# Rescheduling the vector engine's weight-remainder split and bonus steps inside the inversion levels

A Trainium2 kernel in raw Bass, reviewed for correctness before it was run.

## The reference

~~~python
import jax, jax.numpy as jnp
from jax import lax
import numpy as np
D_MODEL = 1024
BATCH = 1
SEQ = 512
DEPTH = 1
CHUNK = 64
RWKV_HEADS = 16
RWKV_HEAD_DIM = 64
RWKV_DIM = RWKV_HEADS * RWKV_HEAD_DIM
DECAY_LORA = 64
ICL_LORA = 64
GATE_LORA = 128
RWKV_COLS = 3 * RWKV_DIM + DECAY_LORA + ICL_LORA + GATE_LORA
RWKV_SPLITS = (RWKV_DIM, 2 * RWKV_DIM, 3 * RWKV_DIM, 3 * RWKV_DIM + DECAY_LORA, 3 * RWKV_DIM + DECAY_LORA + ICL_LORA)
GN_EPS = 64e-5
ATT_HQ = 16
ATT_HKV = 4
ATT_GROUP = ATT_HQ // ATT_HKV
ATT_DH = 64
WINDOW = 128
WINDOW_CHUNKS = WINDOW // CHUNK
Q_COLS = ATT_HQ * ATT_DH
KV_COLS = ATT_HKV * ATT_DH
QKV_COLS = Q_COLS + 2 * KV_COLS
N_BRANCH = 2
GATE_COLS = N_BRANCH * D_MODEL
IN_COLS = RWKV_COLS + QKV_COLS + GATE_COLS
D_FF = 2816
CONV_WIDTH = 3
RMS_EPS = 1e-6
NEG_INF = -1e30
kernel_name = 'hybrid_rwkv7_swa_sink_convffn'
def rmsnorm(x, g):
    xf = x.astype(jnp.float32)
    y = xf * lax.rsqrt(jnp.mean(xf * xf, axis=-1, keepdims=True) + RMS_EPS)
    return (y * g.astype(jnp.float32)).astype(x.dtype)
def token_shift(z):
    return jnp.pad(z[:, :-1], ((0, 0), (1, 0), (0, 0)))
def rwkv7_time_mix(z, mu, w0, w2, a0, a2, g2, k_k, k_a, r_k, lnx_w, lnx_b):
    B, T, _ = z.shape
    f32 = jnp.float32
    z = z + (token_shift(z) - z) * mu
    r, k, v, zw, za, zg = jnp.split(z, RWKV_SPLITS, axis=-1)
    w_log = -jax.nn.softplus(-(w0 + jnp.tanh(zw) @ w2).astype(f32)) - 0.5
    decay = jnp.exp(-jnp.exp(w_log))
    a = jax.nn.sigmoid((a0 + za @ a2).astype(f32))
    g = jax.nn.sigmoid(zg) @ g2
    def heads(t):
        return t.reshape(B, T, RWKV_HEADS, RWKV_HEAD_DIM)
    kf = k.astype(f32)
    kk = heads(kf * k_k.astype(f32))
    kk = kk / jnp.maximum(jnp.sqrt(jnp.sum(kk * kk, axis=-1, keepdims=True)), 1e-12)
    k_mod = kf * (1.0 + (a - 1.0) * k_a.astype(f32))
    rh, wh, kh, vh, ah = heads(r.astype(f32)), heads(decay), heads(k_mod), heads(v.astype(f32)), heads(a)
    def tm(t):
        return jnp.swapaxes(t, 0, 1)
    def step(S, inp):
        r_t, w_t, k_t, v_t, aa_t, bb_t = inp
        sa = jnp.einsum('bhvk,bhk->bhv', S, aa_t)
        S = S * w_t[:, :, None, :] + sa[..., None] * bb_t[:, :, None, :] + v_t[..., None] * k_t[:, :, None, :]
        y_t = jnp.einsum('bhvk,bhk->bhv', S, r_t)
        return S, y_t
    S0 = jnp.zeros((B, RWKV_HEADS, RWKV_HEAD_DIM, RWKV_HEAD_DIM), f32)
    _, y = lax.scan(step, S0, (tm(rh), tm(wh), tm(kh), tm(vh), tm(-kk), tm(kk * ah)))
    y = tm(y)
    mean = jnp.mean(y, axis=-1, keepdims=True)
    var = jnp.mean(jnp.square(y - mean), axis=-1, keepdims=True)
    y = (y - mean) * lax.rsqrt(var + GN_EPS)
    y = y.reshape(B, T, RWKV_DIM) * lnx_w.astype(f32) + lnx_b.astype(f32)
    bonus = jnp.sum(rh * kh * r_k.astype(f32), axis=-1, keepdims=True) * vh
    y = (y + bonus.reshape(B, T, RWKV_DIM)) * g.astype(f32)
    return y.astype(z.dtype)
def window_sink_attention(q, k, v, sink):
    B, T, _ = q.shape
    f32 = jnp.float32
    n_chunks = T // CHUNK
    qb = q.reshape(B, n_chunks, CHUNK, ATT_HKV, ATT_GROUP, ATT_DH).astype(f32)
    kb = k.reshape(B, n_chunks, CHUNK, ATT_HKV, ATT_DH).astype(f32)
    vb = v.reshape(B, n_chunks, CHUNK, ATT_HKV, ATT_DH).astype(f32)
    pad = ((0, 0), (WINDOW_CHUNKS - 1, 0), (0, 0), (0, 0), (0, 0))
    kp = jnp.pad(kb, pad)
    vp = jnp.pad(vb, pad)
    keys = jnp.concatenate([kp[:, i:i + n_chunks] for i in range(WINDOW_CHUNKS)], axis=2)
    vals = jnp.concatenate([vp[:, i:i + n_chunks] for i in range(WINDOW_CHUNKS)], axis=2)
    key_chunk = (jnp.arange(n_chunks)[:, None] - (WINDOW_CHUNKS - 1)
                 + jnp.repeat(jnp.arange(WINDOW_CHUNKS), CHUNK)[None, :])
    valid = key_chunk >= 0
    s = jnp.einsum('bcqhgd,bckhd->bchgqk', qb, keys) * (ATT_DH ** -0.5)
    s = jnp.where(valid[None, :, None, None, None, :], s, NEG_INF)
    sink_logit = jnp.broadcast_to(sink.astype(f32).reshape(ATT_HKV, ATT_GROUP)[None, None, :, :, None, None],
                                  s.shape[:-1] + (1,))
    p = jax.nn.softmax(jnp.concatenate([s, sink_logit], axis=-1), axis=-1)[..., :-1]
    o = jnp.einsum('bchgqk,bckhd->bcqhgd', p, vals)
    return o.reshape(B, T, Q_COLS).astype(q.dtype)
def conv_ffn(h, w_up, conv_w, conv_b, w_down):
    T = h.shape[1]
    u = h @ w_up
    up = jnp.pad(u, ((0, 0), (CONV_WIDTH - 1, 0), (0, 0)))
    c = conv_b + sum(conv_w[i] * up[:, i:i + T] for i in range(CONV_WIDTH))
    gate, val = jnp.split(c, 2, axis=-1)
    return (jax.nn.silu(gate) * val) @ w_down
def setup_inputs(seed: int = 0) -> dict:
    key = jax.random.key(seed)
    ks = jax.random.split(key, 32)
    f32 = jnp.float32
    L = DEPTH
    def nrm(k, shape, scale):
        return jax.random.normal(k, shape, f32) * scale
    return {
        'x': nrm(ks[0], (BATCH, SEQ, D_MODEL), 1.0),
        'norm1_g': 1.0 + nrm(ks[1], (L, D_MODEL), 0.05),
        'w_in': nrm(ks[2], (L, D_MODEL, IN_COLS), D_MODEL ** -0.5),
        'rwkv_mu': jax.random.uniform(ks[3], (L, RWKV_COLS), f32),
        'w0': jax.random.uniform(ks[4], (L, RWKV_DIM), f32, -6.0, 0.0),
        'w2': nrm(ks[5], (L, DECAY_LORA, RWKV_DIM), 0.1),
        'a0': nrm(ks[6], (L, RWKV_DIM), 0.5),
        'a2': nrm(ks[7], (L, ICL_LORA, RWKV_DIM), ICL_LORA ** -0.5),
        'g2': nrm(ks[8], (L, GATE_LORA, RWKV_DIM), GATE_LORA ** -0.5),
        'k_k': 0.85 + nrm(ks[9], (L, RWKV_DIM), 0.05),
        'k_a': 1.0 + nrm(ks[10], (L, RWKV_DIM), 0.05),
        'r_k': nrm(ks[11], (L, RWKV_HEADS, RWKV_HEAD_DIM), 0.1),
        'lnx_w': 1.0 + nrm(ks[12], (L, RWKV_DIM), 0.05),
        'lnx_b': nrm(ks[13], (L, RWKV_DIM), 0.02),
        'b_qkv': nrm(ks[14], (L, QKV_COLS), 0.02),
        'attn_sink': nrm(ks[15], (L, ATT_HQ), 1.0),
        'gate_b': nrm(ks[16], (L, GATE_COLS), 0.1),
        'w_proj_a': nrm(ks[17], (L, RWKV_DIM, D_MODEL), RWKV_DIM ** -0.5),
        'w_proj_b': nrm(ks[18], (L, Q_COLS, D_MODEL), Q_COLS ** -0.5),
        'w_out': nrm(ks[19], (L, D_MODEL, D_MODEL), D_MODEL ** -0.5),
        'norm2_g': 1.0 + nrm(ks[20], (L, D_MODEL), 0.05),
        'w_up': nrm(ks[21], (L, D_MODEL, 2 * D_FF), D_MODEL ** -0.5),
        'conv_w': nrm(ks[22], (L, CONV_WIDTH, 2 * D_FF), CONV_WIDTH ** -0.5),
        'conv_b': nrm(ks[23], (L, 2 * D_FF), 0.02),
        'w_down': nrm(ks[24], (L, D_FF, D_MODEL), D_FF ** -0.5),
        'normf_g': 1.0 + nrm(ks[25], (D_MODEL,), 0.05),
    }
def reference(x, norm1_g, w_in, rwkv_mu, w0, w2, a0, a2, g2, k_k, k_a, r_k, lnx_w, lnx_b,
              b_qkv, attn_sink, gate_b, w_proj_a, w_proj_b, w_out, norm2_g, w_up, conv_w,
              conv_b, w_down, normf_g):
    for l in range(DEPTH):
        h = rmsnorm(x, norm1_g[l])
        z = h @ w_in[l]
        z_rwkv, z_qkv, z_gate = jnp.split(z, (RWKV_COLS, RWKV_COLS + QKV_COLS), axis=-1)
        z_qkv = z_qkv + b_qkv[l]
        q, k, v = jnp.split(z_qkv, (Q_COLS, Q_COLS + KV_COLS), axis=-1)
        gates = jax.nn.sigmoid(z_gate + gate_b[l])
        g_a, g_b = jnp.split(gates, N_BRANCH, axis=-1)
        y_a = rwkv7_time_mix(z_rwkv, rwkv_mu[l], w0[l], w2[l], a0[l], a2[l], g2[l],
                             k_k[l], k_a[l], r_k[l], lnx_w[l], lnx_b[l]) @ w_proj_a[l]
        y_b = window_sink_attention(q, k, v, attn_sink[l]) @ w_proj_b[l]
        x = x + (g_a * y_a + g_b * y_b) @ w_out[l]
        x = x + conv_ffn(rmsnorm(x, norm2_g[l]), w_up[l], conv_w[l], conv_b[l], w_down[l])
    return rmsnorm(x, normf_g)
_drawn_inputs = setup_inputs
def setup_inputs(seed=0):
    import zlib
    import numpy as np
    out = dict(_drawn_inputs(seed))
    spreads = {}
    factors = {'w2': 4.484,
     'k_k': 4.216,
     'k_a': 3.26,
     'lnx_w': 3.757,
     'lnx_b': 8.0,
     'b_qkv': 4.393,
     'attn_sink': 8.0,
     'gate_b': 4.425,
     'conv_b': 4.033}
    for name, (base, spread) in spreads.items():
        noise = np.random.default_rng([zlib.crc32(name.encode()), seed]).standard_normal(out[name].shape)
        drawn = base * np.exp(spread * noise) if base else spread * noise
        out[name] = __import__('jax').numpy.asarray(drawn.astype(out[name].dtype))
    for name, factor in factors.items():
        out[name] = (out[name] * factor).astype(out[name].dtype)
    return out
~~~

## The kernel before

This version passed the check below.

Parts that the change does not touch are left out, as marked.

~~~python
from contextlib import ExitStack, contextmanager
import numpy as np
import concourse.bass as bass
from concourse import mybir
F32 = mybir.dt.float32
F32R = mybir.dt.float32r
F16 = mybir.dt.float16
U32 = mybir.dt.uint32
ALU = mybir.AluOpType
ACT = mybir.ActivationFunctionType
AX = mybir.AxisListType.X
P = 128
T = 512
D = 1024
KT = D // P
NT = T // P
C = 128
HD = 64
PAIRS = 8
DFF = 2816
FT = DFF // P
RW = 3328
QKV = 1536
AC = 64
LEVELS = 7
CHUNK_TILE = (1, 3, 5, 7, 9, 11, 13, 15)
RKV_TILES = 17
FILL_BANK = (7, 4, 7)
SCORE_BANK = (0, 1, 2, 3, 4, 5, 0, 1)
WARM = 24
HALF_EXP = float(-0.5 * np.exp(-0.5))
NEG = -1e30
RAW, HL = 4, 2
N_AUX, N_QKV, N_RKV, N_GATE, N_PROJ, N_OUT, N_UP = 0, 2, 14, 38, 54, 70, 78
N_FILL = N_RKV + RKV_TILES
FILL_V = N_GATE - N_FILL
N_DOWN = N_UP + 2 * FT
N_END = N_DOWN + FT
RESIDENT = FT - 4
LAST_COLS = (slice(0, 512), slice(512, 768), slice(768, 1024))
SEAM = 640
PARAMS, N_PAR = {}, 0
# ... lines 43 to 47 left out
PAR_ROWS = (126, 88, 88)
# ... lines 49 to 65 left out
def build(nc, x, norm1_g, w_in, rwkv_mu, w0, w2, a0, a2, g2, k_k, k_a, r_k, lnx_w, lnx_b,
          b_qkv, attn_sink, gate_b, w_proj_a, w_proj_b, w_out, norm2_g, w_up, conv_w,
          conv_b, w_down, normf_g, out):
    with ExitStack() as ctx:
        def sb(name, shape, dt=F32):
            return ctx.enter_context(nc.sbuf_tensor(name, shape, dt))
        def sem(name):
            return ctx.enter_context(nc.semaphore(name))
# ... lines 74 to 107 left out
        K = 1024
# ... lines 109 to 121 left out
        XHL, ZR, QR, KVR = 0, 32 * K, 80 * K, 96 * K
        WR = KVR + 2 * 2 * (T + AC) * 4
# ... lines 124 to 143 left out
        PREP = WR + 15 * K + 128
# ... lines 145 to 208 left out
        gates = nc.dram_tensor("gates_scratch", (16, P, T), F32, kind="Internal").ap()
        attn = nc.dram_tensor("attn_scratch", (P, KT, T), F32, kind="Internal").ap()
        ps = [ctx.enter_context(nc.psum_tensor(f"ps{b}", [P, T], F32)) for b in range(8)]
# ... lines 212 to 583 left out
        def _(act):
            chain = Chain(act, act_chain)
            def split(n, b, hb, first=False):
                act.wait_ge(loaded[b], load_values(n, b))
                if not first:
                    act.wait_ge(slot_done, n - 1)
                act.activation(flat(whi[:, hb]), flat(raw[:, b]), ACT.Copy).then_inc(w_hi, 1)
# ... lines 591 to 706 left out
            def fill_out(t):
                n, bank = N_FILL + t, FILL_BANK[t % 3]
                if t < FILL_V:
                    keep(z[:, RKV_TILES + t, :], n, bank, RKV_TILES + t)
# ... lines 711 to 714 left out
                biased(gst[:, u, :], n, bank, ACT.Identity, par[:, og + g:og + g + 1])
            def weights(n):
                split(n, n % RAW, n % HL)
            def token_copies(n):
# ... lines 719 to 732 left out
            def invert(n, d, following):
# ... lines 734 to 739 left out
                for lv in range(LEVELS):
# ... lines 741 to 743 left out
                    if lv == 2:
                        act.activation(rkones[:, :], headones[:, :], ACT.Copy, scale=pcol("rk", n))\
                            .then_inc(rk_ready, 1)
                    if lv == 2 and following:
                        table(ACT.Tanh)
                    if lv == 3:
                        fill_out(3 * n)
                        weights(N_FILL + 3 * n + 2)
                    if lv == 5 and following:
                        key_norm_back(n + 1)
                    if lv == 6:
# ... lines 755 to 765 left out
            def rkv(t):
                n = N_RKV + t
                if t < RKV_TILES - 1:
                    weights(n + 2)
                keep(z[:, rkv_tile(t), :], n, t % 2, rkv_tile(t))
                if t == RKV_TILES - 1:
                    weights(n + 2)
            for u in range(4):
                n = N_QKV + 8 + u
# ... lines 775 to 819 left out
            token_copies(0)
            invert(0, None, True)
            for n in range(1, PAIRS):
                following = n < PAIRS - 1
                weights(N_FILL + 3 * n)
                if not following:
                    for i in range(3):
                        act.wait_ge(q_back[i], 16)
# ... lines 828 to 831 left out
                score_copy(n)
                weights(N_FILL + 3 * n + 1)
                token_copies(n)
                invert(n, n - 1, following)
            weights(N_PROJ + 1)
            for i in range(3):
                hi_part(yah, z, i)
# ... lines 839 to 846 left out
            act.activation(flat(gs[:, 0]), flat(gl[:, 0]), ACT.Sigmoid).then_inc(gate_ready, 1)
            weights(N_PROJ + 2)
            act.wait_ge(pair_done, PAIRS)
            act.activation(yah[:, 7, :], z[:, 7, :], ACT.Copy).then_inc(yh_ready, 1)
            def projections(i, first=False):
                for u in range(4):
                    n, m = i * 4 + N_PROJ + u, i * 2 + u // 2
                    if u % 2 == 0 and (u or not first):
                        act.wait_ge(gate_in[u // 2], i * 32 + 32)
                        act.activation(flat(gs[:, u // 2]), flat(gl[:, u // 2]), ACT.Sigmoid)\
                            .then_inc(gate_ready, 1)
                    if u or not first:
                        split(n + 2, u % RAW, u % 2)
                    if u % 2:
# ... lines 861 to 934 left out
        def _(dve):
# ... lines 936 to 942 left out
            for i, (lo, hi) in enumerate(((0, 2), (2, 3), (3, 4))):
# ... lines 944 to 946 left out
                for j in range(lo, hi):
                    dve.tensor_scalar(xt[:, j, :], xt[:, j, :], stat[:, 8 + j:9 + j], None,
                                      ALU.mult).then_inc(x_scaled, 1)
            split(0, 0, 0)
# ... lines 951 to 957 left out
            dve.wait_ge(par_ready, 1)
            dve.tensor_scalar(whalf[:, :], col["w0"], 0.5, None, ALU.mult)
            dve.tensor_scalar(ahalf[:, :], col["a0"], 0.5, None, ALU.mult)
            dve.tensor_scalar(omu[:, :], col["mu"], -1.0, 1.0, ALU.mult, ALU.add)\
                .then_inc(par_ready, 1)
            om = PARAMS["mu"][0]
            def shift(dst, n, bank, mt):
                dve.wait_ge(half_read, n + 1 if isinstance(n, int) and n < 2 else n - (N_RKV - 2) + 1)
                dve.scalar_tensor_tensor(dst[:, 1:T], ps[bank][:, 0:T - 1],
                                         par[:, bass.ds(mt + om, 1)], dst[:, 1:T], ALU.mult,
# ... lines 968 to 975 left out
            def maxima(c):
# ... lines 977 to 984 left out
                chain(dve.tensor_tensor(mx[:, :], mx[:, :], sink[:, :], ALU.max))
                dve.tensor_scalar(nmx[:, :], mx[:, :], -1.0, None, ALU.mult)
                dve.tensor_tensor(es[:, :], sink[:, :], mx[:, :], ALU.subtract)\
                    .then_inc(sc_ready, 1)
# ... lines 989 to 1059 left out
            def key_factors():
                dve.wait_ge(norm_ps, 1)
                sums = ps[2][:, P:2 * P].rearrange("p (j h) -> p j h", j=NT)[:, :, 0:2 * PAIRS]
                chain(dve.tensor_scalar(knorm[:, :, :], sums, 1e-12, None, ALU.max))
                chain(dve.reciprocal(knorm[:, :, :], knorm[:, :, :]))
            def key_norms(n):
                dve.tensor_copy(kqn[:, :].rearrange("p (j h v) -> p j h v", j=NT, h=2),
                                knorm[:, :, 2 * n:2 * n + 2].unsqueeze(3)
                                .to_broadcast([P, NT, 2, HD])).then_inc(kex_ready, 1)
            def deviations(d):
                dve.wait_ge(std_ps, d + 1)
                chain(dve.reciprocal(by_token(ystd[:, :]), by_token(ps[6][:, P:2 * P])))
                spread(ysq, ystd).then_inc(vex_ready, 1)
            def masked(n, f):
                j0, h = (f % 4) // 2 * 2, f % 2
                dst = (gb, gk)[f // 4][:, j0:j0 + 2, h, :]
                if n == 0:
                    dve.wait_ge(cleared, 1 + f // 4)
                dve.wait_ge(g_ps, n * 8 + f + 1)
                dve.memset(carrier[:, f:f + 1], 0.0)
                dve.copy_predicated(dst, causal[:, :].bitcast(U32).unsqueeze(1)
                                    .to_broadcast([P, 2, 2 * C]),
                                    ps[SCORE_BANK[f]][:, :].rearrange("p (j t) -> p j t", j=2))\
                    .then_inc(g_ready, 1)
            def add_bonus(d):
                dve.wait_ge(bonus_ps, d + 1)
                dst, bank = (tile(d + 8), 5) if d < PAIRS - 1 else (bp[:, :], 2)
                chain(dve.tensor_tensor(dst, tile(d + 16), ps[bank][:, :], ALU.mult))
            def scaled_output(d):
                dve.wait_ge(rstd_ps, d + 1)
                dve.wait_ge(y_scaled, d + 1)
                chain(dve.tensor_tensor(ysb[:, :], ysb[:, :], ps[6][:, :], ALU.mult))
            def with_bonus(d):
                product = tile(d + 8) if d < PAIRS - 1 else bp[:, :]
                chain(dve.scalar_tensor_tensor(ysb[:, :], ysb[:, :], pcol("lb", d), product,
                                               ALU.add, ALU.add))
            def gated(d, bank=5):
                dve.wait_ge(gmul_ps, d + 1)
                dve.tensor_tensor(tile(d), ysb[:, :], ps[bank][:, :], ALU.mult)\
                    .then_inc(pair_done, 1)
            def weights(n):
                split(n, n % RAW, n % HL)
            def weights_half(n, half):
                ks = slice(half * KT // 2, (half + 1) * KT // 2)
                if half == 0:
                    dve.wait_ge(w_hi, n + 1)
                last = dve.tensor_tensor(flat(wlo[:, n % HL, ks]), flat(raw[:, n % RAW, ks]),
                                         flat(whi[:, n % HL, ks]).bitcast(F32), ALU.subtract)
                last.then_inc((w_half, w_lo)[half], 1)
            def fill_low(t):
                if t < FILL_V:
                    shift(z[:, RKV_TILES + t, :], N_FILL + t, FILL_BANK[t % 3], RKV_TILES + t)
            def invert(n, d, following):
                dve.wait_ge(rk_product, n + 1)
                dve.wait_ge(n1_ready, n + 1)
                dve.tensor_tensor(xx[:, :, :, :].rearrange("p j h t -> p (j h) t"),
                                  n1[:, :, :, :].rearrange("p j h t -> p (j h) t"),
                                  first_level[:, :].unsqueeze(1).to_broadcast([P, 2 * NT, C]),
                                  ALU.mult).then_inc(x_start, 1)
                for lv in range(LEVELS):
                    for g in range(2):
                        dve.wait_ge(v_ps, n * (2 * LEVELS) + (2 * lv + g + 1))
                        vg = v1[:, 2 * g:2 * g + 2].rearrange("p j h t -> p (j h t)")
                        if lv == 0:
                            yg = yy[:, 2 * g:2 * g + 2].rearrange("p j h t -> p (j h) t")
                            mask = level_mask[:, 0, :].unsqueeze(1).to_broadcast([P, 4, C])
                            dve.tensor_tensor(yg, ps[2 * g][:, :].rearrange("p (u t) -> p u t", t=C),
                                              mask, ALU.mult).then_inc(y_start, 1)
                            continue
                        n_b, m = C >> (lv + 1), 1 << lv
                        mask = low_half(level_mask[:, lv, :], lv).unsqueeze(1)\
                            .to_broadcast([P, 4, n_b, m])
                        by_unit = [low_half(t, lv).rearrange("p (u x) c -> p u x c", u=4)
                                   for t in (vg, ps[2 * g][:, :])]
                        dve.tensor_tensor(by_unit[0], by_unit[1], mask, ALU.mult)\
                            .then_inc(v_ready, 1)
                    if lv:
                        for g in range(2):
                            yg = low_half(yy[:, 2 * g:2 * g + 2].rearrange("p j h t -> p (j h t)"),
                                          lv)
                            dve.wait_ge(y_ps, n * (2 * LEVELS - 2) + (2 * lv - 1 + g))
                            dve.tensor_tensor(yg, low_half(ps[2 * g][:, :], lv), yg, ALU.add)\
                                .then_inc(y_ready[g], 1)
                    if lv in (1, 2) and d is not None:
                        weights_half(N_FILL + 3 * n + 1, lv - 1)
                    if lv == 2 and d is not None:
                        add_bonus(d)
                    if lv == 3 and d is not None:
                        with_bonus(d)
                    if lv == 3:
                        if following:
                            key_norms(n + 1)
                        fill_low(3 * n)
                    if lv == 4:
                        weights(N_FILL + 3 * n + 2)
                    if lv == 5 and d is not None:
                        gated(d)
                    if lv == 6:
                        fill_low(3 * n + 1)
                if following:
                    decays(n + 1)
                dve.wait_ge(z_ps, 2 * (n * NT + 1))
                dve.tensor_copy(zp[:, :], ps[4][:, 0:P]).then_inc(z_ready, 1)
                for g in range(2):
                    dve.wait_ge(n_ps, n * 2 + g + 1)
                    dve.scalar_tensor_tensor(
                        xf[:, 2 * g:2 * g + 2].rearrange("p j h t -> p (j h t)"),
                        xx[:, 2 * g:2 * g + 2].rearrange("p j h t -> p (j h t)"), 2.0,
                        ps[2 * g][:, :], ALU.mult, ALU.add).then_inc(xf_ready, 1)
            def scan(d, pieces):
                def fill(*place):
                    for piece in pieces.get(place, ()):
                        piece()
                fill("first")
                for j in range(NT):
                    if j:
                        dve.wait_ge(z_ps, 2 * (d * NT + j + 1))
                        dve.tensor_copy(zp[:, :], ps[0][:, 0:P]).then_inc(z_ready, 1)
                        fill(j, "z")
                    dve.wait_ge(u_ps, 2 * (d * NT + j + 1))
                    dve.tensor_copy(up[:, j % 2, :], ps[5 - j % 2][:, 0:P]).then_inc(u_ready, 1)
                    fill(j, "u")
                    if j < NT - 1:
                        dve.wait_ge(s_ps, d * (NT - 1) + j + 1)
                        dve.scalar_tensor_tensor(stm[:, (j + 1) % 2, :], ps[4 + j % 2][:, 0:P],
                                                 carry[:, d % 2, j + 1:j + 2], headones[:, :],
                                                 ALU.mult, ALU.mult).then_inc(s_ready, 1)
                        fill(j, "s")
            def y_lo(t, i, order):
                dst, src, hi = ((yal, z, yah), (ybl, qb, ybh))[t]
                dve.wait_ge(yh_ready, order + 1)
                lo_part(flat(dst[:, 2 * i:2 * i + 2]), flat(src[:, 2 * i:2 * i + 2]),
                        flat(hi[:, 2 * i:2 * i + 2]), yl_ready, 1)
            def rkv(t):
                n = N_RKV + t
                weights(n + 2)
                shift(z[:, rkv_tile(t), :], n, t % 2, rkv_tile(t))
            prep = prepare(0)
            for u in range(4):
                if u == 3:
                    dve.wait_ge(misc_in, 16 * 11)
                    maxima(0)
                split(N_QKV + 8 + u + 2, u % RAW, u % 2)
            dve.wait_ge(ps_free, N_RKV)
            for t in range(RKV_TILES):
                if t == 0:
                    normalise(0)
                if t in CHUNK_TILE and t != CHUNK_TILE[-1]:
                    c = CHUNK_TILE.index(t) + 1
                    maxima(c)
                    normalise(c)
                if t - 1 in CHUNK_TILE:
                    c = CHUNK_TILE.index(t - 1)
                    dve.wait_ge(o_ps, 2 * c + 2)
                    dve.tensor_copy(q[:, :, c * AC:(c + 1) * AC],
                                    ps[7][:, :].rearrange("p (t s) -> p t s", s=AC))\
                        .then_inc(o_done, 1)
                if t == RKV_TILES - 2:
                    dve.wait_ge(consts, 3)
                    key_factors()
                    key_norms(0)
                    decays(0)
                if t < RKV_TILES - 1:
                    rkv(t)
            n = N_RKV + RKV_TILES - 1
            for piece in prep[:6]:
                piece()
            shift(z[:, RKV_TILES - 1, :], n, (RKV_TILES - 1) % 2, RKV_TILES - 1)
            for piece in prep[6:]:
                piece()
            weights(n + 2)
            for f in range(8):
                masked(0, f)
            value_tokens(0)
            invert(0, None, True)
            for n in range(1, PAIRS):
                key, rates, factor, modified, removed, a_tilde, r_tilde, b_hat, k_hat = prepare(n)
                scan(n - 1, {("first",): [key], (0, "u"): [rates], (0, "s"): [factor],
                             (1, "u"): [modified], (1, "s"): [removed], (2, "u"): [a_tilde],
                             (2, "s"): [r_tilde], (3, "z"): [b_hat], (3, "u"): [k_hat]})
                weights(N_FILL + 3 * n)
                fill_low(3 * n - 1)
                for f in range(6):
# ... lines 1243 to 1249 left out
            def y_lo_of(dst, src, hi, order):
                dve.wait_ge(yh_ready, order + 1)
                lo_part(dst, src, hi, yl_ready, 1)
            scan(PAIRS - 1, {("first",): [lambda: weights(N_PROJ + 1)],
                             (0, "u"): [lambda: add_bonus(PAIRS - 1)],
                             (0, "s"): [lambda: y_lo(0, 0, 3)],
                             (1, "u"): [lambda: y_lo(0, 1, 4)],
# ... lines 1257 to 1265 left out
            scaled_output(PAIRS - 1)
            with_bonus(PAIRS - 1)
            gated(PAIRS - 1, 3)
            weights(N_PROJ + 2)
            y_lo_of(yal[:, 7, :], z[:, 7, :], yah[:, 7, :], 8)
            def projections(i, first=False):
                for u in range(4):
                    n, m = i * 4 + N_PROJ + u, i * 2 + u // 2
                    if u or not first:
                        split(n + 2, u % RAW, u % 2)
                    dve.wait_ge(slot_done, n + 1)
                    if u % 2 == 0:
                        dve.wait_ge(gate_ready, m + 1)
                        dve.tensor_tensor(ta[:, u // 2, :], ps[7 if first and u == 0 else 0][:, :],
                                          gs[:, u // 2, 1, :],
                                          ALU.mult).then_inc(ps_free, 1)
# ... lines 1282 to 1390 left out
            dve.wait_ge(y_gained, 3)
            dve.tensor_scalar(flat(ot)[:, 0:SEAM], flat(ot)[:, 0:SEAM], stat[:, 8 + j:9 + j], None,
                              ALU.mult).then_inc(out_ready[0], 1)
        @block.tensor
        def _(pe):
            class Tile:
                def __init__(self, n, bank, hi, lo, free, half=None):
                    self.n, self.bank, self.hi, self.lo, self.free, self.k = n, bank, hi, lo, free, 0
                    self.half = half
                def __call__(self, count):
                    n, hb, o = self.n, self.n % HL, ps[self.bank][:, :]
                    for _ in range(count):
                        k = self.k
                        if k == 0 and self.half:
                            pe.wait_ge(w_half, self.half)
                        if k == (KT // 2 if self.half else 0):
# ... lines 1407 to 1416 left out
            class Split:
# ... lines 1418 to 1432 left out
                def low(self, k, last=False):
                    ins = pe.matmul(ps[self.bank][:, :], whi[:, self.hb, k, :], self.src[1][:, k, :],
                                    start=False, stop=last)
                    if last:
                        ins.then_inc(slot_done, 1)
            def product(n, hb, bank, hi, lo, kn=KT, first=True, last=True, tile_n=None, ready=None):
                pe.wait_ge(w_lo, n + 1)
                if first and tile_n is not None:
                    pe.wait_ge(ps_free, tile_n - 1)
                for k in range(kn):
                    if ready:
                        ready(k)
                    pe.matmul(ps[bank][:, :], whi[:, hb, k, :], hi(k), start=first and k == 0,
                              stop=False)
                    pe.matmul(ps[bank][:, :], whi[:, hb, k, :], lo(k), start=False, stop=False)
                    ins = pe.matmul(ps[bank][:, :], wlo[:, hb, k, :], hi(k), start=False,
                                    stop=last and k == kn - 1)
                ins.then_inc(slot_done, 1)
            pe.wait_ge(consts, 1)
# ... lines 1452 to 1551 left out
            def scores(n, d, fill):
                pe.wait_ge(ops_ready, n + 1)
                if n == 0:
                    pe.wait_ge(ps_free, N_FILL)
                for f in range(0, 8, 2):
                    src, j0 = (bp, kp)[f // 4], f % 4
                    if f == 6:
                        pe.wait_ge(g_ready, n * 8 + 2)
                    for j in range(j0, j0 + 2):
                        for h in range(2):
# ... lines 1562 to 1566 left out
                            if j > j0:
                                ins.then_inc(g_ps, 1)
                if d is not None:
                    norm_var(d)
                fill("scores")
                if d is not None:
                    turned_var(d)
                pe.wait_ge(g_ready, n * 8 + 3)
                turned(2, z[:, n + 16, :]).then_inc(tok_ps, 1)
                pe.wait_ge(g_ready, n * 8 + 4)
                turned(3, bp).then_inc(tok_ps, 1)
                if d is not None:
                    deviations(d)
                fill("centred")
                pe.wait_ge(g_ready, n * 8 + 8)
                turned(1, kp).then_inc(tok_ps, 1)
                if d is not None:
                    bonus(d)
            def invert(n, d, following, fill):
# ... lines 1586 to 1598 left out
                for lv in range(LEVELS):
                    if lv == 4 and d is not None:
                        gate(d)
                    if lv == 5 and following:
                        key_norms(n + 1)
                    if lv == 0:
                        fill("tokens")
                    for g in range(2):
# ... lines 1607 to 1622 left out
                        if lv > 1:
                            if lv == 2 and g == 0:
                                pe.wait_ge(tok_ready, n * 2 + 2)
                            transposed(g, lv - 1).then_inc(x_ps, 1)
# ... lines 1627 to 1629 left out
                    for g in range(2):
# ... lines 1631 to 1640 left out
                        ins.then_inc(y_ps, 1)
                    if lv == 6 and following:
                        if d is not None:
                            pe.wait_ge(pair_done, n)
                        pe.wait_ge(kqn_ready, n + 2)
# ... lines 1646 to 1648 left out
                for g in range(2):
# ... lines 1650 to 1656 left out
                    ins.then_inc(r_ps, 1)
                pe.wait_ge(ps_free, N_FILL + 3 * n + 2)
                for h in range(2):
                    hs = slice(h * HD, (h + 1) * HD)
# ... lines 1661 to 1668 left out
                        ins = pe.matmul(ps[2 * g][:, u * C:(u + 1) * C], v1[:, j, h, :],
                                        xx[:, j, h, :], start=True, stop=True)
                    ins.then_inc(n_ps, 1)
                fill("inverse")
            def scan(d, fill):
                heads = [slice(h * HD, (h + 1) * HD) for h in range(2)]
                def output(j, parts):
                    yb = ps[6][:, j * C:(j + 1) * C]
                    for part in parts:
                        for hs, h in zip(heads, range(2)):
                            lhs, rhs = {"v": (vp[:, j, hs], gk[:, j, h, C:2 * C]),
                                        "s": (stm[:, j % 2, hs], ar[:, 1 - d % 2, j, C:2 * C]),
                                        "u": (up[:, j % 2, hs], gb[:, j, h, C:2 * C])}[part]
                            ins = pe.matmul(yb[hs, :], lhs, rhs, start=part == "v", stop=part == "u")
                            if j == NT - 1 and part == "u":
                                ins.then_inc(out_ps, 1)
                zb = ps[0][:, 0:P]
                def chunk_values(j, h):
                    pe.matmul(zb[:, heads[h]], gk[:, j, h, 0:C], vp[:, j, heads[h]], start=h == 0,
                              stop=False)
                for j in range(NT):
                    sb_, ub = ps[4 + j % 2][:, 0:P], ps[5 - j % 2][:, 0:P]
                    if j:
                        fill((j, "state"))
                        pe.wait_ge(s_ready, d * (NT - 1) + j)
                        pe.matmul(zb, ar[:, 1 - d % 2, j, 0:C], stm[:, j % 2, :], start=False,
                                  stop=True).then_inc(z_ps, 2)
                        output(j - 1, "vu" if j == 1 else "vsu")
                    pe.wait_ge(z_ready, d * NT + j + 1)
                    for h, hs in enumerate(heads):
                        pe.matmul(ub[:, hs], xf[:, j, h, :], zp[:, hs], start=True, stop=True)\
                            .then_inc(u_ps, 1)
                    if j < NT - 1:
                        if j:
                            pe.matmul(sb_, ident[:, :], stm[:, j % 2, :], start=True, stop=False)
                        pe.matmul(sb_, ktok[:, j, :], vp[:, j, :], start=j == 0, stop=False)
                        chunk_values(j + 1, 0)
                        if j == 0:
                            chunk_values(1, 1)
                    else:
                        fill("output")
                    pe.wait_ge(u_ready, d * NT + j + 1)
                    if j < NT - 1:
                        pe.matmul(sb_, btok[:, j, :], up[:, j % 2, :], start=False, stop=True)\
                            .then_inc(s_ps, 1)
                        if j:
                            chunk_values(j + 1, 1)
                    else:
                        output(j, "vsu")
            SLOT_A = {"scores": 1, "centred": 1, "tokens": 1, (0, "masks"): 2, (1, "masks"): 1,
                      (1, "update"): 1, (2, "masks"): 1}
            SLOT_C = {(2, "update"): 1, (3, "masks"): 1, (4, "masks"): 2, (5, "masks"): 2,
                      (5, "update"): 1, (6, "masks"): 1}
            SLOT_B = {"remainder": 2, "inverse": 2, (1, "state"): 1, (2, "state"): 1,
                      (3, "state"): 1, "output": 1}
            FILL = {**SLOT_A, **SLOT_C, **SLOT_B}
            FILL_FIRST = {"scores": 1, "centred": 1, "tokens": 1, (0, "masks"): 1, (1, "masks"): 1,
                          (1, "update"): 1, (2, "update"): 1, (3, "masks"): 1, (4, "masks"): 1,
                          (4, "update"): 1, (5, "masks"): 1, (5, "update"): 1, (6, "masks"): 1,
                          (6, "update"): 1, "remainder": 1, "inverse": 2}
            SCAN_FIRST = {(1, "state"): 1}
            FILL_LAST = {"tokens": 1, (0, "masks"): 2, (1, "masks"): 1, (1, "update"): 1,
                         (2, "masks"): 1, (2, "update"): 1, (3, "masks"): 1, (4, "masks"): 2,
                         (4, "update"): 1, (5, "masks"): 1, (5, "update"): 1, (6, "masks"): 1,
                         (6, "update"): 1, "remainder": 1, "inverse": 2}
            class Filler:
                def __init__(self):
                    self.t = -1
                    self.following()
                def following(self):
                    self.t += 1
                    t = self.t
                    if t < 23:
                        free = N_FILL + (t, t - 2, t - 1)[t % 3] if t else N_FILL - 2
                        self.tile = Tile(N_FILL + t, FILL_BANK[t % 3], xs(xh), xs(xl), free,
                                         t // 3 if t % 3 == 1 else None)
                    else:
                        self.tile = None
                def __call__(self, count):
                    for _ in range(count):
                        if self.tile and self.tile.k == KT:
                            self.following()
                        if self.tile:
                            self.tile(1)
                        else:
                            tb.high(3)
            tb = Split(N_PROJ, 7, ybh, ybl, (1, 1, 2, 2, 3, 3, 7, 7), N_PROJ - 1)
            tta = Split(N_PROJ + 1, 1, yah, yal, (4, 4, 5, 5, 6, 6, 8, 9), N_PROJ)
            filler = Filler()
            def by(table):
                return lambda place: filler(table.get(place, 0))
            for t in range(RKV_TILES):
                n = N_RKV + t
                if t == 1:
                    values(0)
                if t in CHUNK_TILE:
                    c = CHUNK_TILE.index(t)
                    pe.wait_ge(probs_ready, c + 1)
                    for u in range(8):
                        ins = pe.transpose(ps[5 + u // 4][:, (u % 4) * P:(u % 4 + 1) * P],
                                           sc[:, u, :], ident[:, :])
                    ins.then_inc(pt_ps, 1)
                    if c < 7:
                        attention_scores(c + 1)
                if t - 1 in CHUNK_TILE:
                    c = CHUNK_TILE.index(t - 1)
                    if c:
                        pe.wait_ge(o_done, c)
                    pe.wait_ge(vtok_ready, c + 1)
                    for u in range(8):
                        if u % 4 == 0:
                            pe.wait_ge(pt_ready, c * 2 + u // 4 + 1)
                        g, ii, half = u // 4, (u // 2) % 2, u % 2
                        o = 4 * g + 2 * ii
                        hs = slice(half * HD, (half + 1) * HD)
                        ins = pe.matmul(ps[7][hs, o * AC:(o + 2) * AC], vtok[:, g, half, :],
                                        pt[:, u, :], start=True, stop=True)
                        if u >= 6:
                            ins.then_inc(o_ps, 1)
                    if c < 7:
                        values(c + 1)
                if t == RKV_TILES - 2:
                    pe.wait_ge(consts, 3)
                    pe.wait_ge(misc_in, 16 * 11)
                    pe.wait_ge(vtok_ready, 8)
                    key_sums()
                    small_products(0, (3, 4))
                if t == RKV_TILES - 1:
                    key_norms(0, 2)
                product(n, t % 2, t % 2, xs(xh), xs(xl), tile_n=n,
                        ready=(lambda k: turned_sums() if k == 4 else None)
                        if t == RKV_TILES - 2 else None)
            pe.wait_ge(o_done, 8)
            filler(6)
            scores(0, None, by(FILL_FIRST))
            invert(0, None, True, by(FILL_FIRST))
            for n in range(1, PAIRS):
                pe.wait_ge(xf_ready, n * 2)
                pe.wait_ge(kqn_ready, n + 1)
                pe.wait_ge(tanh_ready, n * 2 + 2)
                scan(n - 1, by(FILL if n > 1 else SCAN_FIRST))
                scores(n, n - 1, by(FILL))
                invert(n, n - 1, n < PAIRS - 1, by(FILL if n < PAIRS - 1 else FILL_LAST))
            assert filler.t == 23 and tb.m == 12
            pe.wait_ge(xf_ready, 2 * PAIRS)
            bonus(PAIRS - 1, 2)
            gate(PAIRS - 1, 3)
            scan(PAIRS - 1, lambda place: tta.high(3))
            tb.high(4)
            tta.high(1)
            norm_var(PAIRS - 1)
# ... lines 1820 to 1854 left out
            for m in range(KT):
                n, u = N_OUT + m, m % 4
                def step(k):
                    if m == 0:
                        pe.wait_ge(ml_ready, k + 1)
                    if k == 1:
# ... lines 1861 to 1864 left out
                        ins.then_inc(res_ps, 1)
                    if k == 4 and m >= 2:
                        turn_x1(m - 2)
                product(n, u % 2, u % 2, xs(mh), xs(ml), tile_n=n, ready=step)
# ... lines 1869 to 1905 left out
            for u in range(RESIDENT):
                pe.wait_ge(w_lo, N_DOWN + u + 1)
                pe.wait_ge(hl_ready, u + 1)
                for j in (1, 2, 3, 0):
                    if u == 0 and j == 0:
                        pe.wait_ge(ps_free, N_DOWN)
                    ins = down(u, j, (0, 1), False)
# ... lines 1913 to 1920 left out
_INS = ["x", "norm1_g", "w_in", "rwkv_mu", "w0", "w2", "a0", "a2", "g2", "k_k", "k_a", "r_k",
        "lnx_w", "lnx_b", "b_qkv", "attn_sink", "gate_b", "w_proj_a", "w_proj_b", "w_out",
        "norm2_g", "w_up", "conv_w", "conv_b", "w_down", "normf_g"]
def kernel(**inputs):
# ... lines 1925 to 1928 left out
    for name in _INS:
        a = np.ascontiguousarray(inputs[name])
        arrays[f"in_{name}"] = a
        args.append(nc.dram_tensor(f"in_{name}", a.shape, mybir.dt.from_np(a.dtype),
                                   kind="ExternalInput").ap())
    args.append(nc.dram_tensor("out", (1, T, D), F32, kind="ExternalOutput").ap())
# ... lines 1935 to 1937 left out
~~~

## The change

The change spreads the vector engine's side work more evenly over the seven inversion levels. The low part of the third fill tile of each pair after the first is now computed in two halves, at levels 4 and 5, in gaps where the engine would otherwise wait for the level's second product. The bonus product and its addition each move one level later to make room. The tensor engine's threshold on `w_half` is renumbered because two tiles per pair after the first now count on that semaphore.

~~~diff
--- before.py
+++ after.py
@@ -1132,8 +1132,10 @@
                         by_unit = [low_half(t, lv).rearrange("p (u x) c -> p u x c", u=4)
                                    for t in (vg, ps[2 * g][:, :])]
                         dve.tensor_tensor(by_unit[0], by_unit[1], mask, ALU.mult)\
                             .then_inc(v_ready, 1)
+                    if lv in (4, 5) and d is not None:
+                        weights_half(N_FILL + 3 * n + 2, lv - 4)
                     if lv:
                         for g in range(2):
                             yg = low_half(yy[:, 2 * g:2 * g + 2].rearrange("p j h t -> p (j h t)"),
                                           lv)
@@ -1141,18 +1143,19 @@
                             dve.tensor_tensor(yg, low_half(ps[2 * g][:, :], lv), yg, ALU.add)\
                                 .then_inc(y_ready[g], 1)
                     if lv in (1, 2) and d is not None:
                         weights_half(N_FILL + 3 * n + 1, lv - 1)
-                    if lv == 2 and d is not None:
-                        add_bonus(d)
-                    if lv == 3 and d is not None:
-                        with_bonus(d)
                     if lv == 3:
+                        if d is not None:
+                            add_bonus(d)
                         if following:
                             key_norms(n + 1)
                         fill_low(3 * n)
                     if lv == 4:
-                        weights(N_FILL + 3 * n + 2)
+                        if d is None:
+                            weights(N_FILL + 2)
+                        else:
+                            with_bonus(d)
                     if lv == 5 and d is not None:
                         gated(d)
                     if lv == 6:
                         fill_low(3 * n + 1)
@@ -1740,9 +1743,9 @@
                     t = self.t
                     if t < 23:
                         free = N_FILL + (t, t - 2, t - 1)[t % 3] if t else N_FILL - 2
                         self.tile = Tile(N_FILL + t, FILL_BANK[t % 3], xs(xh), xs(xl), free,
-                                         t // 3 if t % 3 == 1 else None)
+                                         2 * (t // 3) - 1 if t % 3 == 1 and t > 1 else None)
                     else:
                         self.tile = None
                 def __call__(self, count):
                     for _ in range(count):
~~~

## The check

The check is the build for the chip, then a run in the instruction-level simulator with its race detector on. The run must end, and the outputs must be finite and agree with the reference within bounds. The ways it can end:

A. it passes
B. a data race: two accesses to the same memory (SBUF, PSUM or DRAM) that nothing orders, a PSUM bank conflict among them
C. a semaphore race: a wait that different increments can meet, or an increment or clear that is not ordered with a wait and can change what the wait sees
D. deadlock or hang: instructions wait on each other for ever, whether the build finds the cycle, the simulator stops, or the run times out
E. NaN or inf turns up in an output or on the way
F. wrong values: finite, but they differ from the reference by more than the check allows
G. a read of memory that was never written or still holds another tile's data, or an access out of bounds
H. the build refuses the kernel: no space, an operand or instruction that the hardware rules do not allow, or a check of the builder such as low-precision accumulation
I. the chip stops the program with an error

## The review, before the run

**Counts on `w_half`.** The vector engine now increments it twice for each n from 1 to 7. Tile 3n+1 gives value 2n-1 and tile 3n+2 gives 2n. `2 * (t // 3) - 1 if t % 3 == 1 and t > 1` yields 1 for t=4, 3 for t=7 and 13 for t=22. All match. t=1 gets None, as the falsy 0 did before. One engine makes all visible increments, in order.

**`w_lo` order.** For tile 3n+2, `w_lo` now rises at level 5. That is after tile 3n+1 (level 2) and before `weights(N_FILL + 3 * (n+1))`, so the order holds. Tile 3n+2 has `half=None`, so it should wait for the full count. It starts at "remainder" for n=1..6. For n=7 the tile is N_PROJ, first used by `tb.high(3)` at (6, "update"). Both come after level 5.

**`wlo` and `whi` reuse.** `weights_half(…, 0)` waits `w_hi >= n+1`. The scalar engine raises that only after `slot_done >= n-1`, so tile 3n has left slot n%2. Safe.

**Deadlock from the earlier `w_hi` wait at level 4.** The scalar engine issues that split at its level 3, after `fill_out(3 * n)`. It needs tile 3n done. SLOT_A gives 1+1+1+2+1+1+1 = 8 steps, ending at (2, "masks"), and FILL_LAST reaches the same point. Nothing there needs the vector engine's level 4. Safe.

**`with_bonus` at level 4.** It touches `ysb` and the product, and `gated` still follows at level 5 on the same engine. Safe.

**`add_bonus(d)` at level 3: PSUM bank 5.** This deserves the least trust. For d < 7, `add_bonus` reads the whole of `ps[5]` (`tile(d + 16), ps[bank][:, :]`). The tensor engine then writes the gate product into the same bank: `gated(d, bank=5)` reads `ps[5]`, and `if lv == 4 and d is not None: gate(d)` is the first statement of its level 4. Only the last pair uses separate banks (2 and 3).

`add_bonus` signals only through `chain(...)`. No semaphore visible here says that the bonus has been read. Before the change the order came from the levels:
- `add_bonus` ran at the end of vector level 2.
- The level 3 `v_ready` increments came after it.
- The tensor engine's level 3 update presumably needs those increments to use the masked `v1`, so `gate` at level 4 was behind the read.

Now the vector engine does, at level 3, `v_ready`, then a wait on `y_ps`, then two adds with `y_ready`, and only then `add_bonus`. Both level 3 signals come before the read. The next `v_ready` is level 4's, which depends on `v_ps` products that the tensor engine issues after `gate(d)`.

With n=1, d=0, the tensor engine issues its level 3 update with `y_ps`. FILL has no (3, "update") entry, so it goes straight to `gate(0)` and bank 5. The vector engine meanwhile needs that same `y_ps` before its two adds and the read. The gate matmul is unordered with the read and probably runs first. `bonus_ps` orders only the write before the read, and `pair_done` at level 6 comes too late.

The PSUM page of the Trainium skill says a tensor-engine write and a vector-engine read of one bank and quadrant collide if nothing separates them. The race detector should report it at n=1. Without a detector, the bonus would be multiplied from gate values.

The open point is the body of `gate`, which is not shown. A wait there that covers `add_bonus` would close the race, but no signal for it is visible.

**Other checks.** Shapes and dtypes of the half split are those already used for tile 3n+1. No allocation changes. Numerics are unchanged if the order holds.

Chances: A 19%, B 70%, C 2%, D 4%, E 0.5%, F 3%, G 1%, H 0.4%, I 0.1%.

Forecast: B

## The result

The version failed with a data race.

~~~text
PsumBankConflict: PSUM bank conflict (core 0): DVE READ(ps5) and the earlier PE WRITE(ps5) both use PSUM bank 5, partitions 0-31, and nothing orders them: the earlier instruction is PE instruction #1523 and engine DVE is only synchronized with PE instructions through #1522. Two engines may not access one 2048-byte PSUM bank within the same 32-partition quadrant at the same time, reads included and whether or not their bytes overlap (here partitions 0-127 on PE and 0-127 on DVE): the bank is one single-ported RAM per partition and the hardware does not arbitrate. On trn2 the NEFF runs to completion and NRT reports TRAINIUM_NC_ERROR_TYPE_PSUM_COLLISION (NRT_EXEC_COMPLETED_WITH_ERR, code 1004), a colliding read can return corrupted data and a colliding Activation or DVE write is mostly dropped; measured for every pairing of a PE write, an Activation read or write and a DVE read or write in one block, clean across quadrants and across banks. Order the two with a semaphore wait, or put them on different banks. (neuron-cc's scheduler fences such pairs, in a pass concourse does not run; Tile serializes the accesses to each PSUM bank.)
Prior Instruction I-6126 :  PE Matmult out=[dt.float32@ps5_set:[[512, 128], [1, 512]]] in=[dt.float32@lora_g_in_set:[[512, 128], [1, 512]], dt.float32@g2s_set:[[1024, 128], [1, 128]]] start_tensor_calc=True stop_tensor_calc=True tile_size=(128, 128) tile_position=(0, 0)  update:S[gmul_ps]++1
Current Instruction I-2984 : DVE TensorTensor wait:S[bonus_ps]>=1 out=[dt.float32@z_51_set+4096:[[12288, 128], [1, 512]]] in=[dt.float32@z_51_set+8192:[[12288, 128], [1, 512]], dt.float32@ps5_set:[[512, 128], [1, 512]]] op=AluOpType.mult  update:S[dve_chain]++1
~~~

## The repair

A later version passed the same check. Against the failing version:

~~~diff
--- before.py
+++ after.py
@@ -1136,23 +1136,23 @@
                     if lv in (4, 5) and d is not None:
                         weights_half(N_FILL + 3 * n + 2, lv - 4)
                     if lv:
                         for g in range(2):
                             yg = low_half(yy[:, 2 * g:2 * g + 2].rearrange("p j h t -> p (j h t)"),
                                           lv)
                             dve.wait_ge(y_ps, n * (2 * LEVELS - 2) + (2 * lv - 1 + g))
                             dve.tensor_tensor(yg, low_half(ps[2 * g][:, :], lv), yg, ALU.add)\
                                 .then_inc(y_ready[g], 1)
-                    if lv in (1, 2) and d is not None:
-                        weights_half(N_FILL + 3 * n + 1, lv - 1)
+                    if lv in (1, 3) and d is not None:
+                        weights_half(N_FILL + 3 * n + 1, lv // 2)
+                    if lv == 2 and d is not None:
+                        add_bonus(d)
                     if lv == 3:
-                        if d is not None:
-                            add_bonus(d)
                         if following:
                             key_norms(n + 1)
                         fill_low(3 * n)
                     if lv == 4:
                         if d is None:
                             weights(N_FILL + 2)
                         else:
                             with_bonus(d)
                     if lv == 5 and d is not None:
~~~

## Why

**The fault.** The change moves `add_bonus(d)` on the vector engine from the end of level 2 to level 3. There it stands after the level's `v_ready` and `y_ready` increments. `add_bonus` reads all of bank 5 for every pair but the last: `dst, bank = (tile(d + 8), 5) if d < PAIRS - 1`. The tensor engine writes the gate product into the same bank, since `gated` later reads it with `bank=5`. It does so at the first statement of its level 4: `if lv == 4 and d is not None: gate(d)`.

**The message.** The DVE instruction waits for `bonus_ps` >= 1. `add_bonus` waits for `d + 1`, so d = 0, and that is `invert` with n = 1. The offsets agree: with 512 columns per tile, 4096 is tile 8 and 8192 is tile 16, which are `d + 8` and `d + 16`. The PE instruction takes `lora_g_in` and `g2s`, updates `gmul_ps` and writes `ps5`. It is the gate product that `gated` waits for.

**Order of events.**
1. At level 3 the vector engine raises `v_ready` twice, waits for `y_ps`, performs two adds with `y_ready`, and only then reaches `add_bonus`.
2. The tensor engine raises `y_ps` with its level 3 products. `FILL` has no `(3, "update")` entry, so the gate product can follow at once.
3. The read is therefore ordered after the level 3 products but not against the gate product. This fits "only synchronized with PE instructions through #1522", with the gate product as #1523. That #1522 is the last level 3 product is inferred, because the instruction is not printed.
4. `bonus_ps` orders only the bonus write before the read. `add_bonus` itself updates only `dve_chain`. The tool's "nothing orders them" settles that no wait in `gate` covers the read.

The tool names the gate write as the earlier instruction. Where that write has finished before the read, the bonus has been replaced and the read takes gate values.

**Why it passed before.** `add_bonus` at the end of level 2 came before the vector engine's level 3 `v_ready`. The tensor engine's level 3 products presumably wait for that masked `v1`, and `gate` follows them in program order. The read was thus behind a signal that the tensor engine had to see. The tensor engine's waits inside the level loop are among the lines left out, so this link is inferred. Two passing versions, both with the read at level 2, support it.

**The repair.** The cure is `if lv == 2 and d is not None: add_bonus(d)`, together with the removal of the call under `lv == 3`. It restores the order, by the same inference through the level 3 `v_ready`, and is a real ordering, not a way around the check. It is still implicit: neither `add_bonus` nor the repair adds a semaphore for bank 5.

The change to `if lv in (1, 3)` with `lv // 2` does not order bank 5. It gives halves 0 and 1 at levels 1 and 3, and so moves the second half of tile 3n+1 out of level 2.

These parts of the failing change stay in the passing version, so they were not the fault:
- `weights_half(N_FILL + 3 * n + 2, lv - 4)` at levels 4 and 5;
- the threshold `2 * (t // 3) - 1`;
- `with_bonus(d)` at level 4.

A semaphore raised by `add_bonus` and awaited before `gate` would also order the two; not run.

**Not settled.** The run stopped at the first conflict. Whether pairs d = 1 to 6 would conflict too is not run, though the read and the call of `gate` are the same code for them.

## On a chip

Yes, the hazard is real there, though whether it strikes depends on timing. The PSUM page of the Trainium skill and the tool message both say that hardware does not arbitrate a tensor-engine write against a vector-engine read in one bank and quadrant: on a collision the run ends with status 1004 and the read can return wrong data. Even without an overlap in time, a gate write that lands first makes `add_bonus` multiply by gate values, as the code shows; a chip run was not run.

## The review in hindsight

The review named the cause, the bank, the trip and the letter. The deciding step was to list the vector engine's signals on either side of the moved read: "Both level 3 signals come before the read." It then saw nothing later than those signals that the tensor engine's gate write visibly needs. Asking what had ordered the pair before the change, and finding the level 3 `v_ready`, pointed to the move as what removed the order.

The review checked `bonus_ps` and `pair_done` as possible orders and dismissed each with a reason. It marked the body of `gate` as the open point.

One small gap is that it did not go through the vector engine's signals between the read and the next `v_ready`, such as `kex_ready` from `key_norms(n + 1)`. These come after the read and could in principle have carried the order. The tool's message shows that they did not.

## What to carry to other kernels

When an instruction is moved later within one engine's stream, list the semaphore increments that it crosses. Any of them may have been the only thing telling another engine that a bank had been read. If a PSUM bank serves two products in turn, look for a signal from the first product's reader to the second product's writer; a wait from writer to reader is only half of the order. An order that comes from the position of unrelated signals can be lost by a reschedule even though none of the waits or counts that carried it changes.
